# A change to a kernel

A Trainium2 kernel in raw Bass. Each change is traced through the code before it is run; then its result is given, and at the end why.

## The inputs

From the reference program:

~~~python
D_MODEL = 1024
BATCH = 1
SEQ = 512
DEPTH = 1
PLE_DIM = 256
D_MIX = D_MODEL
CONV_WIDTH = D_MIX // 2
CONV_HEADS = 8
POOL_WIDTH = D_MIX - CONV_WIDTH
POOL_WINDOWS = (2, 4, 8, 16)
POOL_GROUP = POOL_WIDTH // len(POOL_WINDOWS)
IN_PROJ_WIDTH = 3 * CONV_WIDTH + POOL_WIDTH
CONV_K = 3
PEER_HEADS = 8
PEER_QDIM = 256
PEER_HALF = PEER_QDIM // 2
N_KEYS = 128
N_EXPERTS = N_KEYS * N_KEYS
PEER_TOPK = 16
TOKEN_BLOCK = 128
EPS = 1e-6
DEPTH_2 = 2
CTX_LEN = 256
GRID_W = 64
N_MIXERS = 3
ROPE_BASE = 10000.0
BLOCK = 128
A_HEADS = 16
A_KV_HEADS = 4
A_GROUP = A_HEADS // A_KV_HEADS
A_HEAD_DIM = D_MODEL // A_HEADS
A_WIDTH = A_HEADS * A_HEAD_DIM
A_KV_WIDTH = A_KV_HEADS * A_HEAD_DIM
A_IN = 2 * A_WIDTH + 2 * A_KV_WIDTH
WINDOW = 128
B_HEADS = 16
B_NOPE = 64
B_ROPE = 32
B_V = 64
B_Q_LORA = D_MODEL // 2
B_KV_LORA = D_MODEL // 4
B_WIDTH = B_HEADS * B_V
B_IN = B_Q_LORA + B_KV_LORA + B_ROPE + B_WIDTH
C_INNER = 2 * D_MODEL
C_HEAD_DIM = 64
C_HEADS = C_INNER // C_HEAD_DIM
def setup_inputs(seed=0):
    out = dict(first_inputs(seed))
    for name, value in second_inputs(seed + 1).items():
        if name != "x":
            out[name + "_2"] = value
    return out
def setup_inputs(seed=0):
    import zlib
    import numpy as np
    out = dict(_drawn_inputs(seed))
    spreads = {}
    factors = {'g_ple': 7.696,
     'ctx_2': 3.675,
     'ada_b_2': 7.697,
     'norm_g_2': 8.0,
     'a_sink_2': 8.0,
     'b_q_norm_2': 8.0,
     'b_w_uq_2': 3.58,
     'b_kv_norm_2': 8.0}
    for name, (base, spread) in spreads.items():
        noise = np.random.default_rng([zlib.crc32(name.encode()), seed]).standard_normal(out[name].shape)
        drawn = base * np.exp(spread * noise) if base else spread * noise
        out[name] = __import__('jax').numpy.asarray(drawn.astype(out[name].dtype))
    for name, factor in factors.items():
        out[name] = (out[name] * factor).astype(out[name].dtype)
    return out
~~~

## The kernel

This version passes the check below. Parts that the changes do not touch are left out, as marked.

~~~python
import math
from collections import Counter
import numpy as np
import concourse.bass as bass
from concourse import mybir
from concourse.alu_op_type import AluOpType as ALU
# ... lines 7 to 12 stand in the diff
T = 512
NT = T // P
C = 256
TC = T + C
D = 1024
KC = D // P
EPS = 1e-6
POOL_WINDOWS = (2, 4, 8, 16)
PAD = max(POOL_WINDOWS) // 2
HEADS, TOPK, KEYS = 8, 16, 128
# ... lines 23 to 36 stand in the diff
BLOCK = 8
QUAD = 4
QUADS = N // QUAD
A_SCALE = 64 ** -0.5
B_SCALE = 96 ** -0.5
WINDOW = 128
MASKED = -1e30
SBUF_AT = 16512
# ... lines 45 to 48 left out
CONSTANTS = dict(ident=P, rot_a=P, rot_b=P, iota=P, mask=3 * P, cos_a=T, sin_a=T, cos_b=T, sin_b=T)
def columns(parts):
    at, out = 0, {}
# ... lines 52 to 75 left out
class Signals:
    def __init__(self, nc, known):
        self.nc, self.known = nc, known
        self.sems, self.count, self.value = {}, Counter(), {}
# ... lines 80 to 83 left out
    def tick(self, name, key, by=1):
        assert (name, key) not in self.value, (name, key)
        self.count[name] += by
        self.value[name, key] = self.count[name]
        return self.sem(name), by
    def at(self, name, key):
        value = self.known[name, key] if self.known else 1
        return self.sem(name), value
def write(nc, d, known):
    s = Signals(nc, known)
    tick, at = s.tick, s.at
    nc.alloc_sbuf_tensor("fence", [P, 92 * T], F32)
    arena = nc.alloc_sbuf_tensor_at("arena", [P, 92 * T], F32, offset=SBUF_AT)
    def area(first, *shape):
        flat = arena[:, first * T:first * T + math.prod(shape)]
        if len(shape) == 2:
            return flat.rearrange("p (a b) -> p a b", b=shape[1])
        if len(shape) == 3:
            return flat.rearrange("p (a b c) -> p a b c", b=shape[1], c=shape[2])
        return flat
    def columns_at(first, n):
        return arena[:, first:first + n]
    def rounded(name, first, *shape):
        return nc.alloc_sbuf_tensor_at(name, [P, *shape], F32R, offset=SBUF_AT + first * T * 4)[
            tuple(slice(None) for _ in range(len(shape) + 1))]
# ... lines 109 to 114 left out
    hh, hl = rounded("hidden_high", 38, DOWN_RING, N), rounded("hidden_low", 41, DOWN_RING, N)
    wh = [rounded(f"weights{i}_high", 64 + 4 * i, KC, P) for i in range(2)]
    wl = [rounded(f"weights{i}_low", 66 + 4 * i, KC, P) for i in range(2)]
    vec = nc.alloc_sbuf_tensor("vec", [P, N_VEC], F32)
    con = nc.alloc_sbuf_tensor("con", [P, N_CON], F32)
    ones = nc.alloc_sbuf_tensor("ones", [P, P], F32)
    eps = nc.alloc_sbuf_tensor("eps", [P, 2], F32)
    ada = nc.alloc_sbuf_tensor("ada", [P, 2, 3, KC, 2], F32)
    rstd = nc.alloc_sbuf_tensor("rstd", [P, T], F32)
    squares = [nc.alloc_sbuf_tensor(f"square{i}", [P, T], F32) for i in range(SQUARE_RING)]
    gathered = nc.alloc_sbuf_tensor("gathered", [P, T], F32)[:, :]
    fin_gain = nc.alloc_sbuf_tensor("fin_gain", [P, KC], F32)
    small = nc.alloc_sbuf_tensor("small", [P, 16, 8], F32)
    far_sink = nc.alloc_sbuf_tensor("far_sink", [P, 16], F32)
    psum = nc.alloc_psum_tensor("psum", [P, 8 * T], F32)
    bank = [psum[:, b * T:(b + 1) * T] for b in range(8)]
# ... lines 131 to 133 left out
    def K(name, rows=slice(0, P)):
# ... lines 135 to 137 left out
    win = [columns_at(first * T, T + 2 * PAD) for first in (41, 43)]
    pool_w, sub_keys, inv_count = area(80, 4, P), area(85, 16, KEYS), area(76, 4, T)
    pooled = area(72, 4, T)
    mix = area(24, KC, T)
    q = area(32, 16, T)
    idx = [area(82, NT, ENTRIES), area(83, NT, ENTRIES)]
    gate = area(84, NT, ENTRIES)
# ... lines 145 to 162 stand in the diff
    stage = [area(24, KEYS, STAGE), area(32, KEYS, STAGE)]
    iota = K("iota")
    hidden = area(10, HID_RING, N)
    weight = area(24, 2 * STAGES, BLOCK * STAGE)
    ada_w = [area(8 + 2 * j, D) for j in range(ADA_RING)]
    cond = area(12, 2, D)
# ... lines 169 to 171 left out
    choice_f, chosen, row_act, row_w = (columns_at(91 * T + i * P, P) for i in range(4))
# ... lines 173 to 180 left out
    v_rows = [area(36, TC), columns_at(36 * T + TC, TC)]
    a_go = area(76, KC, TC)
    tmp = area(90, T)
    qr = [columns_at(8 * T + c * TC, TC) for c in range(5)] + [columns_at(72 * T + c * TC, TC) for c in range(2)] + [
        columns_at(88 * T, TC)]
    prob = [columns_at(first * T, 641) for first in (36, 38, 46, 90)]
# ... lines 187 to 199 left out
    wq_at = (slice(0, 96), slice(96, 224))
    wq_v = [w[:, 0:896].rearrange("p (k n) -> p k n", n=224) for w in pair_w]
    wk_v = [w[:, 896:1152].rearrange("p (k n) -> p k n", n=128) for w in pair_w]
    b_prob = [columns_at(44 * T, TC), columns_at(44 * T + TC, TC), columns_at(60 * T, TC)]
    b_probt = [[area(first + 3 * half, TC // P, 2 * P) for half in range(2)] for first in (64, 10)]
    rope_rows = (slice(64, 96), slice(32, 64))
    head_rows = (slice(0, 96), slice(0, P))
# ... lines 207 to 222 left out
    def gain_of(name, c):
        of = {"mix": "g_mix", "ffn": "g_ffn", "ple": "g_ple", "final": "g_final", "out": "final_g", "b_cq": "q_norm",
              "b_ckv_x": "kv_norm", "b_ckv_ctx": "kv_norm"}
        if name in of:
            return V(of[name], c)
        if name == "a_x":
            return fin_gain[:, c:c + 1]
        layer, j = "ab".index(name[0]), int(name.endswith("ctx"))
# ... lines 231 to 240 left out
    def a_job(j):
        i, rest = divmod(j, 2 * (TC // P))
        return i, rest % 2, rest // 2
    def b_job(j):
        pair, rest = divmod(j, 2 * NT)
# ... lines 246 to 261 left out
    ROWS = []
    for n in range(ENTRIES + ROW_LAG):
        ROWS += [("u", n)] * (n < ENTRIES) + [("v", n - ROW_LAG)] * (n >= ROW_LAG)
    ROW_STEPS = [("job", j) for j in range(JOBS)] + [("up", n) for n in range(1, KEYS - UNDER_ROUTER)] + [
        ("down", e) for e in range(KEYS)]
    ROWS_AT = {step: [] for step in ROW_STEPS}
    LAST_ROWS = KEYS - 4
    used = rest = 0
    for step in ROW_STEPS:
# ... lines 271 to 275 left out
        else:
            rest = rest or len(ROWS) - used
            more = (n + 1) * rest // LAST_ROWS - n * rest // LAST_ROWS if n < LAST_ROWS else 0
        ROWS_AT[step] = list(range(used, used + more))
# ... lines 280 to 286 left out
    for at_step, step in enumerate(ROW_STEPS):
# ... lines 288 to 295 left out
    def tensor(PE):
# ... lines 297 to 400 left out
        def up_unit(i):
            if i >= 4:
                PE.wait_ge(*at("gelued", i - 4))
# ... lines 404 to 408 left out
        def keys_of(job):
            t, heads = job // 2, range(job % 2 * 4, job % 2 * 4 + 4)
            for i in range(2):
# ... lines 412 to 416 left out
                for n, head in enumerate(heads):
                    last = PE.matmul(bank[job % 2 * 2 + i][:, n * KEYS:(n + 1) * KEYS],
                                     q[:, head * 2 + i, t * P:(t + 1) * P], sub_keys[:, head * 2 + i, :], start=True, stop=True)
                last.then_inc(*tick("keyed", (job, i)))
        for n in range(UNDER_ROUTER):
# ... lines 422 to 424 left out
            if n - 2 in JOB_UNIT[:JOBS - 1]:
                keys_of(JOB_UNIT.index(n - 2) + 1)
        def scatter(i):
# ... lines 428 to 432 left out
            elif i == 0:
                PE.wait_ge(*at("entered", 2))
            for j in range(QUAD):
                last = PE.matmul(bank[b][:, j * KEYS:(j + 1) * KEYS], hot1[:, b * QUAD + j, :],
                                 hot0[:, b * QUAD + j, :], start=True, stop=True)
# ... lines 438 to 443 stand in the diff
            last.then_inc(*tick("turned", a))
        for n in range(1, KEYS - UNDER_ROUTER):
            up_unit(UNDER_ROUTER + n)
            for i in range(quads_before(n - 1), quads_before(n)):
                scatter(i)
        for e in range(KEYS):
            u = unit("down", e)
            w, r = u % 2, e % DOWN_RING
            PE.wait_ge(*at("weights", u))
            PE.wait_ge(*at("hidden_low", e))
            for n in range(KC):
                if e == 0 and n < 4:
                    PE.wait_ge(*at("staged", QUADS - 4 + n))
                elif e == 0:
                    PE.wait_ge(*at("gelued", KEYS - 8 + n))
# ... lines 459 to 488 left out
        def rope(key, dst, b, rows, rot):
            PE.matmul(bank[b][0:rows, 0:T], rot, dst[0:rows, 0:T], start=True, stop=True).then_inc(
                *tick("rotated", key))
# ... lines 492 to 593 left out
        def turn(key, j, probs, n):
            PE.wait_ge(*at("normed", (key, j)))
            if j:
                PE.wait_ge(*at("prob_t", (key, j - 1)))
            for b in range(n):
                last = PE.transpose(PT[:, b * P:(b + 1) * P], probs[j % PROBS][:, b * P:(b + 1) * P], K("ident"))
            last.then_inc(*tick("prob_turned", (key, j)))
        def a_weigh(i, piece):
# ... lines 602 to 608 left out
            for half in range(2):
# ... lines 610 to 619 left out
                else:
                    j = piece - 2
                    t0, t1 = max(0, j - 1), min(NT, j + 2)
                    cols = local[:, j * 3 * P + (t0 - j + 1) * P:j * 3 * P + (t1 - j + 1) * P]
# ... lines 624 to 743 left out
        def b_weigh(pair, two, piece):
# ... lines 745 to 748 left out
            for half in range(2):
                head = 2 * pair + half
# ... lines 751 to 755 left out
        for step in range(6):
# ... lines 757 to 782 left out
    def scalar(ACT):
        ACT.wait_ge(*at("filled", "eps"))
        def high_weights(u):
# ... lines 786 to 790 left out
            ACT.activation(wh[u % 2], slots[u % RING], AF.Copy).then_inc(*tick("weights_high", u))
# ... lines 792 to 798 left out
        def root(name):
            chunks, width, b = NORMS[name]
            ACT.wait_ge(*at("norm_sum", (name, chunks - 1)))
            bias = eps[:, 1:2] if name == "a_x" else eps[:, 0:1]
            scale = 1.0 / (EPS * chunks * P) if name == "final" else 1.0 / (chunks * P)
            ACT.activation(inverse[name][:, 0:width], bank[b][:, 0:width], AF.Sqrt, bias=bias, scale=scale).then_inc(
                *tick("rooted", name))
        def highs(name):
            for c in range(NORMS[name][0]):
                high = norm_parts(name)[0][:, c, :]
                ACT.wait_ge(*at("normed", (name, c)))
                if shift_of(name, c) is None:
                    ACT.activation(high, normed_at(name, c), AF.Copy).then_inc(*tick("high", (name, c)))
                else:
                    ACT.activation(high, normed_at(name, c), AF.Identity, bias=shift_of(name, c)).then_inc(
# ... lines 814 to 816 left out
        def high_part(name, k, src, high):
            ACT.activation(high, src, AF.Copy).then_inc(*tick("high", (name, k)))
# ... lines 819 to 827 left out
        for n in range(16):
# ... lines 829 to 834 left out
            if n % 2 == 0 and n < 12:
                ACT.wait_ge(*at("unit", u))
                ACT.activation(up[:, n, PAD:PAD + T] if n < 4 else z[:, (n - 4) // 2, :], bank[n % 4], AF.Copy).then_inc(
                    *tick(*taken(n)))
            if n % 2 == 0 and 6 <= n <= 12:
                c = (n - 6) // 2
                ACT.wait_ge(*at("z", c))
                ACT.activation(mix[:, c, :], z[:, c, :], AF.Copy, scale=V("conv_w", 4 + c)).then_inc(*tick("conv0", c))
        for g in range(4):
            ACT.wait_ge(*at("pool_sum", g))
            ACT.activation(mix[:, 4 + g, :], bank[4 + g], AF.Copy, scale=V("pool_scale", g)).then_inc(
# ... lines 846 to 862 left out
        for n in range(16):
# ... lines 864 to 866 left out
            if n % 2 == 0:
                ACT.wait_ge(*at("unit", u))
                ACT.activation(q[:, n, :], bank[n % 4], AF.Copy).then_inc(*tick("q_a", n))
        def one_hots(i):
# ... lines 871 to 874 left out
            for j in range(QUAD):
                t = PICKED + i * QUAD + j
                last = ACT.activation(hot1[:, b * QUAD + j, :], iota, AF.Square, bias=entry[1][:, t:t + 1], scale=-1.0)
            last.then_inc(*tick("distance", i))
            ACT.wait_ge(*at("distance", i))
            ACT.activation(group, group, AF.Relu, bias=ones[:, 0:1], scale=-1.0).then_inc(*tick("hot1_odd", i))
        def up_unit(i):
            u = unit("up", i)
            high_weights(u + 1)
            if i > UNDER_ROUTER:
# ... lines 885 to 894 stand in the diff
        for half in range(2):
# ... lines 896 to 904 stand in the diff
                ACT.wait_ge(*at("row_used", ROWS.index(("u", (g + 1) * GROUP - 1))))
                ACT.activation(part, part, AF.Gelu_apprx_tanh).then_inc(*tick("row_act", g))
# ... lines 907 to 913 stand in the diff
        def stage_gates(i):
            half, where = i // (STAGE // QUAD), i % (STAGE // QUAD)
            if where == 0 and half >= 2:
                ACT.wait_ge(*at(f"g_out{half % 2}", half - 2))
            ACT.wait_ge(*at("scattered", i))
            ACT.activation(stage[half % 2][:, :, where * QUAD:(where + 1) * QUAD],
                           bank[i % 4].rearrange("p (j k) -> p k j", j=QUAD), AF.Copy).then_inc(*tick("staged", i))
        def load_gates(block):
            if block >= 2:
                ACT.wait_ge(*at("weighted", (block - 1) * BLOCK - 1))
# ... lines 924 to 930 stand in the diff
            ACT.activation(entry[a][:, PICKED:T], bank[a][:, PICKED:T], AF.Copy).then_inc(*tick("entered", a))
        ACT.wait_ge(*at("entered", 1))
        for n in range(1, KEYS - UNDER_ROUTER):
            up_unit(UNDER_ROUTER + n)
            for i in range(quads_before(n - 1), quads_before(n)):
# ... lines 936 to 941 left out
        def hidden_high(e):
            if e >= DOWN_RING:
                ACT.wait_ge(*at("unit", unit("down", e - DOWN_RING)))
            ACT.wait_ge(*at("weighted", e))
            ACT.activation(hh[:, e % DOWN_RING, :], hidden[:, e % HID_RING, :], AF.Copy).then_inc(
# ... lines 947 to 993 left out
        for p in range(2):
# ... lines 995 to 998 left out
            ACT.activation(kt[:, p, 0:T], bank[(1, 5)[p]], AF.Copy).then_inc(*tick("kt", p))
        for p in range(2):
# ... lines 1001 to 1003 left out
            ACT.activation(v_rows[p][:, 0:T], bank[(2, 0)[p]], AF.Copy).then_inc(*tick("v_rows", p))
        def v_evict(p):
            ACT.wait_ge(*at("v_turned", p))
            ACT.activation(vt[:, :, p * P:(p + 1) * P], PT[:, 0:TC].rearrange("p (t v) -> p t v", v=P), AF.Copy).then_inc(
# ... lines 1008 to 1022 left out
        for i in range(8):
# ... lines 1024 to 1028 left out
            ACT.activation(qr[i][:, 0:T], bank[2 * (i % 4)], AF.Copy).then_inc(*tick("qr", i))
        ACT.activation(mask_r[:, 3 * P:4 * P], K("ident"), AF.Copy)
        ACT.activation(mask_r[:, 0:3 * P], K("mask"), AF.Copy).then_inc(*tick("mask_r", 0))
        def exponents(key, j, probs, lo, hi, scale, turned):
            sm = small[:, j % 16, :]
            ACT.wait_ge(*at("maxed", (key, j)))
            if turned >= 0:
                ACT.wait_ge(*at("prob_turned", (key, turned)))
            ACT.activation(probs[j % len(probs)][:, 0:hi - lo], SC[j % 2][:, lo:hi], AF.Exp, bias=sm[:, 1:2], scale=scale,
                           accum_out=sm[:, 2:3]).then_inc(*tick("exped", (key, j)))
# ... lines 1039 to 1097 left out
        for n in range(2):
# ... lines 1099 to 1102 left out
            ACT.activation(ckv[:, n, 0:T], bank[(0, 4)[n]], AF.Copy).then_inc(*tick("ckv", n))
# ... lines 1104 to 1109 left out
        for i in range(2):
            ACT.activation(kh[0][0:96, i, 0:T], bank[2][0:96, 0:T], AF.Copy).then_inc(*tick("kr_x", i))
        for n in range(4):
# ... lines 1113 to 1115 left out
            ACT.activation(cq[:, n, :], bank[B_BANKS[n]], AF.Copy).then_inc(*tick("cq", n))
# ... lines 1117 to 1139 left out
        for n in range(2 * (TC // P)):
            t, half = divmod(n, 2)
            ACT.wait_ge(*at("v_up", n))
            ACT.activation(vp[:, t, half * T:(half + 1) * T], bank[B_BANKS[n % 8]], AF.Copy).then_inc(*tick("vp", n))
        def project(pair, step):
            k, q = kh[pair % 2], qh[pair % 2]
            if step < 2:
                cols, n = (slice(0, T), T) if step == 0 else (slice(T, TC), C)
# ... lines 1148 to 1151 left out
                ACT.activation(k[64:P, 1, cols], bank[7][64:P, 0:n], AF.Copy).then_inc(*tick("k_head", (pair, step)))
            elif step % 2 == 0:
                i = step // 2 - 1
                ACT.wait_ge(*at("q_up", (pair, i)))
                ACT.activation(q[head_rows[i], i, :], bank[7][head_rows[i], :], AF.Copy).then_inc(*tick("qh", (pair, i)))
        def b_exponents(j):
            exponents("b", j, b_prob, 0, TC, B_SCALE, j - PROBS)
        def b_turn(j):
# ... lines 1160 to 1163 left out
            ACT.activation(b_probt[t // 2][half][:, :, t % 2 * P:(t % 2 + 1) * P],
                           PT[:, 0:TC].rearrange("p (n c) -> p n c", c=P), AF.Copy).then_inc(*tick("prob_t", ("b", j)))
        for step in range(6):
# ... lines 1167 to 1189 left out
    def vector(DVE):
        DVE.wait_ge(*at("vec_loaded", 0))
        def low_weights(u):
# ... lines 1193 to 1195 left out
            DVE.tensor_tensor(wl[u % 2], slots[u % RING], wh[u % 2].bitcast(F32), ALU.subtract).then_inc(
                *tick("weights", u))
        def invert(name):
            one = inverse[name][:, 0:NORMS[name][1]]
            DVE.wait_ge(*at("rooted", name))
            DVE.reciprocal(one, one).then_inc(*tick("rstd", name))
            DVE.wait_ge(*at("rstd", name))
        def normalise_chunk(name, c):
            DVE.scalar_tensor_tensor(normed_at(name, c), norm_src[name][:, c, :], gain_of(name, c),
                                     inverse[name][:, 0:NORMS[name][1]], ALU.mult, ALU.mult).then_inc(
                                         *tick("normed", (name, c)))
        def norm(name):
            def low_part(c):
# ... lines 1209 to 1211 left out
                DVE.scalar_tensor_tensor(low, normed_at(name, c), 0.0 if shift is None else shift, high.bitcast(F32),
                                         ALU.add, ALU.subtract).then_inc(*tick("low", (name, c)))
# ... lines 1214 to 1221 left out
        def low_part(name, k, src, high, low):
            DVE.wait_ge(*at("high", (name, k)))
            DVE.tensor_tensor(low, src, high.bitcast(F32), ALU.subtract).then_inc(*tick("low", (name, k)))
        def step(key, inst):
            inst.then_inc(*tick("step", key))
            DVE.wait_ge(*at("step", key))
        def modulate(u):
            for j in ADA_AT[u]:
                DVE.wait_ge(*at(f"ada{j % ADA_RING}_in", j))
                for i in range(2):
                    if j and i == 0:
                        DVE.wait_ge(*at("ada_used", (j - 1, 0)))
                    DVE.scalar_tensor_tensor(ada_w[j % ADA_RING] if i else spent, ada_w[j % ADA_RING], 1.0,
                                             cond[:, i, :], ALU.mult, ALU.mult,
                                             accum_out=ada_v[:, 2 * j + i:2 * j + i + 1]).then_inc(
# ... lines 1237 to 1241 left out
        for n in range(16):
# ... lines 1243 to 1249 left out
            elif n % 2 and n < 12:
# ... lines 1251 to 1253 left out
                DVE.tensor_tensor(z[:, c, :], bank[n % 4], z[:, c, :], ALU.mult).then_inc(*tick(*taken(n)))
            elif n >= 8 and n % 2 == 0:
# ... lines 1256 to 1258 left out
                step(("conv1", c), DVE.scalar_tensor_tensor(y[:, 1:T], z[:, c, 0:T - 1], V("conv_w", c), y[:, 1:T],
                                                            ALU.mult, ALU.add))
                DVE.scalar_tensor_tensor(y[:, 0:T - 1], z[:, c, 1:T], V("conv_w", 8 + c), y[:, 0:T - 1],
                                         ALU.mult, ALU.add).then_inc(*tick("conv2", c))
            if n >= 12:
# ... lines 1264 to 1266 left out
                DVE.tensor_tensor(mix[:, c, :], bank[n % 4], mix[:, c, :], ALU.mult).then_inc(*tick(*taken(n)))
# ... lines 1268 to 1271 left out
        for n in range(8):
# ... lines 1273 to 1276 left out
            DVE.tensor_tensor(h[:, n, :], bank[n % 4], h[:, n, :], ALU.add).then_inc(*tick("mixed_in", n))
# ... lines 1278 to 1280 left out
        norm("ffn")
        for n in range(16):
            u = unit("w_q", n)
            if n:
                low_weights(u + 1)
            modulate(u)
# ... lines 1287 to 1371 stand in the diff
            DVE.wait_ge(*at(f"row{j % ROW_RING}_in", j))
            if table == "u":
                if entry == 0:
                    DVE.wait_ge(*at("x_rows", 1))
                DVE.scalar_tensor_tensor(one, one, 1.0, x_rows, ALU.mult, ALU.mult,
                                         accum_out=row_act[:, entry:entry + 1]).then_inc(*tick("row_used", j))
                return
            group = slice(entry, entry + GROUP)
            if entry % GROUP == 0:
                if entry == 0:
                    DVE.wait_ge(*at("gated", 1))
                DVE.wait_ge(*at("row_act", entry // GROUP))
                DVE.tensor_tensor(row_w[:, group], row_act[:, group], gate[:, 0, group], ALU.mult).then_inc(
                    *tick("row_w", entry // GROUP))
                DVE.wait_ge(*at("row_w", entry // GROUP))
            weight_of = row_w[:, entry:entry + 1]
            if entry == 0:
                DVE.tensor_scalar(row_acc, one, weight_of, None, ALU.mult).then_inc(*tick("row_used", j))
            else:
# ... lines 1391 to 1403 stand in the diff
            first = PICKED + i * QUAD
            if i >= 4:
                DVE.wait_ge(*at("scattered", i - 4))
            if i % 2 == 0:
                wide = entry[1][:, first:first + QUAD].rearrange("p (j o) -> p j o", o=1).to_broadcast([P, QUAD, KEYS])
                DVE.tensor_tensor(hot1[:, b * QUAD:(b + 1) * QUAD, :], keys, wide, ALU.is_equal).then_inc(
                    *tick("hot1_even", i))
            for j in range(QUAD):
                t = first + j
                last = DVE.tensor_scalar(hot0[:, b * QUAD + j, :], iota, entry[0][:, t:t + 1], entry[2][:, t:t + 1],
                                         ALU.is_equal, ALU.mult)
            last.then_inc(*tick("hot0", i))
        DVE.wait_ge(*at("entered", 2))
        for n in range(1, KEYS - UNDER_ROUTER):
# ... lines 1418 to 1420 left out
            for j in ROWS_AT["up", n]:
                use_row(j)
        def hidden_low(e):
            DVE.wait_ge(*at("weighted", e))
            DVE.wait_ge(*at("hidden_high", e))
            DVE.tensor_tensor(hl[:, e % DOWN_RING, :], hidden[:, e % HID_RING, :],
                              hh[:, e % DOWN_RING, :].bitcast(F32), ALU.subtract).then_inc(*tick("hidden_low", e))
        hidden_low(0)
        for e in range(KEYS):
# ... lines 1430 to 1432 left out
            for j in ROWS_AT["down", e]:
                use_row(j)
        for n in range(KC):
            DVE.wait_ge(*at("summed_down", n))
            DVE.tensor_tensor(h[:, n, :], bank[n], h[:, n, :], ALU.add).then_inc(*tick("peer_added", n))
        DVE.wait_ge(*at("ada_used", (47, 1)))
        biased = ada_v.rearrange("p (a j) -> p a j", j=2)
        step("biased", DVE.tensor_tensor(biased, biased, ada_b.rearrange("p (a o) -> p a o", o=1).to_broadcast([P, 48, 2]),
                                         ALU.add))
        ng = vec[:, VEC["norm_g"][0]:VEC["norm_g"][0] + 16].rearrange("p (l c) -> p l c", c=KC)
        for j in range(2):
            for layer in range(2):
                gain = ada[:, layer, 1, :, j]
                DVE.scalar_tensor_tensor(gain, gain, 1.0, ng[:, layer, :], ALU.add, ALU.mult).then_inc(
# ... lines 1447 to 1449 left out
        step("fin_gain", DVE.tensor_tensor(fin_gain[:, :], ada[:, 0, 1, :, 0], vec[:, first:first + KC], ALU.mult))
        sinks = vec[:, VEC["sink"][0]:VEC["sink"][0] + 16]
        step("far_sink", DVE.tensor_scalar(far_sink[:, :], sinks, 1.0 / A_SCALE, None, ALU.mult))
# ... lines 1453 to 1455 left out
        for n in range(KC):
# ... lines 1457 to 1460 left out
            DVE.tensor_tensor(sig[n % 2], sig[n % 2], bank[4 + n % 4], ALU.mult).then_inc(*tick("ple_gated", n))
            DVE.wait_ge(*at("ple_gated", n))
            DVE.tensor_tensor(h[:, n, :], h[:, n, :], sig[n % 2], ALU.add).then_inc(*tick("ple_added", n))
# ... lines 1464 to 1468 left out
        def rope(key, dst, b, rows, cos, sin, rotated=None):
            DVE.wait_ge(*at("rotated", rotated or key))
            DVE.tensor_tensor(tmp[rows, 0:T], bank[b][rows, 0:T], sin, ALU.mult).then_inc(*tick("rope_sin", key))
            step(("rope_cos", key), DVE.tensor_tensor(dst[rows, 0:T], dst[rows, 0:T], cos, ALU.mult))
            DVE.tensor_tensor(dst[rows, 0:T], dst[rows, 0:T], tmp[rows, 0:T], ALU.add).then_inc(*tick("roped", key))
            DVE.wait_ge(*at("roped", key))
# ... lines 1475 to 1502 left out
        def maxima(key, j, lo, hi, scale, sink=None, scored=None):
            sc, sm = SC[j % 2], small[:, j % 16, :]
            DVE.wait_ge(*at("scored", (key, j if scored is None else scored)))
# ... lines 1506 to 1508 left out
            DVE.tensor_scalar(sm[:, 1:2], sm[:, 0:1], -scale, None, ALU.mult).then_inc(*tick("maxed", (key, j)))
        def normalise(key, j, probs, n):
            pr, sm = probs[j % len(probs)], small[:, j % 16, :]
            DVE.wait_ge(*at("exped", (key, j)))
            step(("inverse", key, j), DVE.reciprocal(sm[:, 3:4], sm[:, 2:3]))
            DVE.tensor_scalar(pr[:, 0:n], pr[:, 0:n], sm[:, 3:4], None, ALU.mult).then_inc(*tick("normed", (key, j)))
# ... lines 1515 to 1520 left out
        def a_gates(i, part):
# ... lines 1522 to 1525 left out
            DVE.tensor_tensor(go, bank[6][:, 0:n], go, ALU.mult).then_inc(*tick("a_gated", (i, part)))
# ... lines 1527 to 1547 left out
        def context_out(n, b):
# ... lines 1549 to 1552 left out
            DVE.scalar_tensor_tensor(ctx[:, n, :], bank[b][:, C:2 * C], gain, ctx[:, n, :],
                                     ALU.mult, ALU.add).then_inc(*tick("a_ctx_out", n))
        def x_out(n, b):
            DVE.wait_ge(*at("unit", unit("a_out", n)))
            DVE.scalar_tensor_tensor(h[:, n, :], bank[b], ada[:, 0, 2, n, 0:1], h[:, n, :], ALU.mult, ALU.add).then_inc(
# ... lines 1558 to 1578 left out
        for i in range(2):
            context_sum(u, 3, kh[0][0:96, i, T:TC], slice(0, 96)).then_inc(*tick("kr_ctx", i))
# ... lines 1581 to 1603 left out
        def b_gates(pair):
            gx = b_go[:, pair, 0:T]
            DVE.wait_ge(*at("weighed", ("b", pair, 1)))
            DVE.tensor_tensor(gx, bank[6], gx, ALU.mult).then_inc(*tick("b_gated", pair))
# ... lines 1608 to 1627 left out
        for n in range(KC):
# ... lines 1629 to 1631 left out
            DVE.scalar_tensor_tensor(h[:, n, :], bank[b], ada[:, 1, 2, n, 0:1], h[:, n, :], ALU.mult, ALU.add).then_inc(
# ... lines 1633 to 1635 left out
    def gpsimd(POOL):
# ... lines 1637 to 1639 left out
        def gather(name, c):
# ... lines 1641 to 1648 left out
            POOL.tensor_tensor(total, square(name, 0) if c == 1 else total, square(name, c), ALU.add).then_inc(
# ... lines 1650 to 1654 left out
        for g, w in enumerate(POOL_WINDOWS):
            POOL.wait_ge(*at(*taken(g)))
            src, span, have = up[:, g, :], 1, T + 2 * PAD
            while span < w:
                dst = win[int(math.log2(span)) % 2]
                have -= span
                POOL.tensor_tensor(dst[:, 0:have], src[:, 0:have], src[:, span:span + have], ALU.add).then_inc(
# ... lines 1662 to 1665 left out
            POOL.tensor_tensor(pooled[:, g, :], src[:, lo:lo + T], inv_count[:, g, :], ALU.mult).then_inc(
                *tick("window", (g, "mean")))
            POOL.wait_ge(*at("window", (g, "mean")))
            POOL.tensor_tensor(pooled[:, g, :], pooled[:, g, :], up[:, g, PAD:PAD + T], ALU.subtract).then_inc(
# ... lines 1670 to 1672 left out
        def fetch_row(j):
            if j >= len(ROWS):
                return
            if j >= ROW_RING:
                POOL.wait_ge(*at("row_used", j - ROW_RING))
            table, entry = ROWS[j]
            POOL.indirect_dma_start(rows[j % ROW_RING], None, d[f"{table}_rows"], bass.IndirectOffsetOnAxis(
                ap=chosen[:, entry:entry + 1].bitcast(U32), axis=0)).then_inc(*tick(f"row{j % ROW_RING}_in", j, 16))
        for i in range(UNDER_ROUTER + 1):
            u = unit("up", i) + 1
# ... lines 1683 to 1692 stand in the diff
            one = hidden[:, e % HID_RING, :].rearrange("p (s t) -> p s t", t=STAGE)
            block = weight[:, e // BLOCK % 2 * STAGES:(e // BLOCK % 2 + 1) * STAGES, :]
            gates = block.rearrange("p s (e t) -> p s e t", t=STAGE)[:, :, e % BLOCK, :]
            POOL.wait_ge(*at(f"hidden{e % HID_RING}_in", e))
            POOL.wait_ge(*at(f"g{e // BLOCK % 2}_in", e // BLOCK))
            POOL.tensor_tensor(one, one, gates, ALU.mult).then_inc(*tick("weighted", e))
        for kind, n in ROW_STEPS[JOBS:]:
# ... lines 1700 to 1704 left out
            for j in ROWS_AT[kind, n]:
                fetch_row(j + ROW_RING)
# ... lines 1707 to 1716 left out
    def sync(SP):
        def load_unit(u):
            if RING <= u < N_UNITS:
                SP.wait_ge(*low_done(u - RING))
            if unit("down") <= u < unit("ple"):
                e = u - unit("down")
                SP.dma_start(slots[u % RING].rearrange("p k n -> p (k n)"), d["v_rows"][e * P:(e + 1) * P, :]).then_inc(
                    *tick(f"slot{u % RING}_loaded", u, 16))
            elif u < N_UNITS:
                at_u = u if u < unit("down") else u - KEYS
                SP.dma_start(slots[u % RING], d["stream"][at_u, :, :, :]).then_inc(
                    *tick(f"slot{u % RING}_loaded", u, 16))
        def load(name, key, dst, src):
            SP.dma_start(dst, src).then_inc(*tick(name, key, 16))
        for c in range(4):
            load(f"x{c}_loaded", 0, h[:, 2 * c:2 * c + 2, :], d["x"][:, 2 * c:2 * c + 2, :])
        load_unit(0)
        load("vec_loaded", 0, vec[:, :], d["vectors"])
        load_unit(1)
        load("cond_loaded", 0, cond, d["cond"])
        def load_ada(j):
            if j >= ADA_RING:
                SP.wait_ge(*at("ada_used", (j - ADA_RING, 1)))
            load(f"ada{j % ADA_RING}_in", j, ada_w[j % ADA_RING], d["ada_w"][j, :, :])
        for j in range(ADA_RING):
# ... lines 1742 to 1744 left out
        load("inv_count_loaded", 0, inv_count, d["inv_count"])
        load("pool_w_loaded", 0, pool_w, d["pool_w"])
        load("con_loaded", 0, con[:, :], d["constants"])
        load("sub_keys_loaded", 0, sub_keys, d["sub_keys"])
        for u in range(unit("up")):
            load_unit(u + RING)
            for j in ADA_AT[u]:
                if j + ADA_RING < 48:
                    load_ada(j + ADA_RING)
        load_unit(unit("up") + RING)
# ... lines 1755 to 1766 stand in the diff
            store_hidden(UNDER_ROUTER + n)
            for part in range(STAGES):
                last = (part + 1) * (STAGE // QUAD) - 1
                if quads_before(n - 1) <= last < quads_before(n):
                    SP.wait_ge(*at("staged", last))
                    load(f"g_out{part % 2}", part, d["G"][part, :, :, :], stage[part % 2])
            if n == KEYS - UNDER_ROUTER - LAST_UPS + 2:
                for part in (0, 1):
                    SP.wait_ge(*at(f"g_out{part}", STAGES - 2 + part))
                for e in range(HID_RING):
                    load_hidden(e)
        load("ple_loaded", 0, ple_w, d["ple_w"])
        load("emb_loaded", 0, emb, d["p"])
        for e in range(KEYS):
            load_unit(unit("down", e) + RING + 1)
            if e + HID_RING < KEYS:
                load_hidden(e + HID_RING)
        SP.wait_ge(*at("weighted", KEYS - 1))
        load("ctx_loaded", 0, ctx, d["ctx"])
        for u in range(unit("ple") + RING + 1, unit("a_k") + RING + 1):
            load_unit(u)
        for u in range(unit("a_k") + RING + 1, unit("b_gate", 7) + RING + 1):
            load_unit(u)
            if u == unit("b_gate") + RING:
                SP.wait_ge(*at("normed", ("b_ckv_ctx", 1)))
                load("wv_loaded", 0, wv, d["wv"])
        for pair in range(8):
            if pair >= 2:
                SP.wait_ge(*at("q_up", (pair - 2, 1)))
            load(f"pair{pair % 2}_loaded", pair, pair_w[pair % 2], d["pair_w"][pair, :, :])
        for u in range(unit("b_gate", 7) + RING + 1, N_UNITS):
            load_unit(u)
        for i in range(4):
            SP.wait_ge(*at("normed", ("out", 2 * i + 1)))
            load(f"out{i}_written", 0, d["out"][:, 2 * i:2 * i + 2, :], xn[:, 2 * i:2 * i + 2, :])
        for i in range(4):
            SP.wait_ge(*at(f"out{i}_written", 0))
# ... lines 1804 to 1831 left out
        at = CON[name][0]
# ... lines 1833 to 1838 left out
    put("iota", np.tile(np.arange(P, dtype=np.float32), (P, 1)))
# ... lines 1840 to 1851 left out
def kernel(**inputs):
# ... lines 1853 to 1904 left out
    def build(known):
# ... lines 1906 to 1908 left out
        d["hidden"] = nc.dram_tensor("hidden", (KEYS, P, N), F32, kind="Internal").ap()
# ... lines 1910 to 1916 left out
~~~

## The check

Each version is built for the chip and then run in the instruction-level simulator with its race detector on. The run must end, and the outputs must be finite and agree with the reference within bounds. A version can fail by a data race, a semaphore race, a deadlock, NaN or inf, wrong values, a read of memory that it has not written, or a refusal by the build. The simulator fills memory that was never written with NaN and refuses most reads of bytes that still belong to an earlier tile. The race detector takes semaphore waits and drains, with what follows from them, as order. Queue order serves between TensorE's matmuls and transposes, except in the row-tile case below; on another engine it does not order a compute instruction's write after an earlier compute instruction's read, whatever the distance. It also counts as data races, when nothing orders them, two engines on one PSUM bank and 32-partition quadrant, reads included; two matmuls from different row tiles of one tiling mode into one bank and quadrant; and two Pool instructions in which different Q7 cores both read or both write the same 16 partitions, the cores being counted from each operand's start partition. A wait on an engine's compute instruction covers its earlier compute instructions. Most reads of SBUF or PSUM bytes last written under another tensor's name are refused, padding included.

## Change 1, to the kernel above

~~~diff
--- before.py
+++ after.py
@@ -7,6 +7,7 @@
 F32 = mybir.dt.float32
 F32R = mybir.dt.float32r
 U32 = mybir.dt.uint32
+BF16 = mybir.dt.bfloat16
 AF = mybir.ActivationFunctionType
 AX = mybir.AxisListType
 P = 128
@@ -23,14 +24,15 @@
 ENTRIES = HEADS * TOPK
 RING = 4
 JOBS = 2 * NT
-JOB_UNIT = [0, 8, 17, 29, 41, 53, 65, 77, 88]
+JOB_UNIT = [0, 8, 17, 26, 38, 51, 63, 76, 88]
 UNDER_ROUTER = JOB_UNIT[-1]
 LAST_UPS = 8
-HID_RING, DOWN_RING, ROW_RING, ADA_RING = 4, 3, 4, 2
+HID_RING, DOWN_RING, ROW_RING, ADA_RING, OUT_RING = 4, 3, 4, 2, 3
 PICKED = P
 N = T - PICKED
 GROUP = 8
-JOB_ROWS = [0, 0, 6, 10, 10, 10, 10, 10]
+JOB_ROWS = [0, 0, 0, 13, 13, 13, 13, 14]
+PLACES = 14
 ROW_LAG = sum(JOB_ROWS) + 6
 STAGE = 32
 STAGES = N // STAGE
@@ -145,18 +147,20 @@
     scr = area(26, 2, NT, KEYS)
     cand = area(28, NT, TOPK * TOPK)
     scr2 = area(30, NT, TOPK * TOPK)
-    eq = area(76, NT * TOPK, TOPK)
+    eq = nc.alloc_sbuf_tensor_at("eq", [P, NT, TOPK, TOPK], BF16, offset=SBUF_AT + 76 * T * 4)[:, :, :, :]
+    iota16 = nc.alloc_sbuf_tensor("iota16", [P, TOPK], BF16)[:, :]
     misc = arena[:, 78 * T:80 * T]
     val = misc[:, 0:128].rearrange("p (s t k) -> p s t k", s=2, t=NT)
-    ind = misc[:, 128:256].rearrange("p (s t k) -> p s t k", s=2, t=NT)
-    indf = misc[:, 256:384].rearrange("p (s t k) -> p s t k", s=2, t=NT)
+    ind = [misc[:, a:a + 128].rearrange("p (s t k) -> p s t k", s=2, t=NT) for a in (128, 256)]
+    indf = nc.alloc_sbuf_tensor_at("indf", [P, 2, NT, TOPK], BF16, offset=SBUF_AT + (78 * T + 704) * 4)[:, :, :, :]
     top = misc[:, 384:448].rearrange("p (t k) -> p t k", t=NT)
     pos = misc[:, 448:512].rearrange("p (t k) -> p t k", t=NT)
     ab = misc[:, 512:640].rearrange("p (s t k) -> p s t k", s=2, t=NT)
-    abf = misc[:, 640:768].rearrange("p (s t k) -> p s t k", s=2, t=NT)
+    abf = nc.alloc_sbuf_tensor_at("abf", [P, 2, NT, TOPK], BF16, offset=SBUF_AT + (78 * T + 640) * 4)[:, :, :, :]
     ex = [misc[:, 768 + 64 * i:832 + 64 * i].rearrange("p (t k) -> p t k", t=NT) for i in range(2)]
-    tot = misc[:, 896:900]
-    gelued = [area(8 + i, N) for i in range(2)]
+    tot = [misc[:, 896 + 4 * i:900 + 4 * i] for i in range(2)]
+    less = misc[:, 904:908]
+    gelued = [columns_at(8 * T, N), columns_at(8 * T + N, N), columns_at(13 * T, N)]
     entry = [area(40, T), area(41, T), area(42, T)]
     hot1 = area(43, 16, KEYS)
     hot0 = area(76, 16, KEYS)
@@ -438,6 +442,7 @@
             last.then_inc(*tick("scattered", i))
         up_unit(UNDER_ROUTER)
         PE.wait_ge(*at("gated", JOBS - 1))
+        PE.wait_ge(*at("picked", (JOBS - 1, 1)))
         for a, src in enumerate((idx[0], idx[1], gate)):
             for t in range(PICKED // P, NT):
                 last = PE.transpose(bank[a][:, t * P:(t + 1) * P], src[:, t, :], K("ident"))
@@ -885,10 +890,10 @@
                 for g in range(quads_before(i - UNDER_ROUTER - 1), quads_before(i - UNDER_ROUTER)):
                     if g % 2:
                         one_hots(g)
-            if i >= 2:
-                ACT.wait_ge(*at(f"hidden_out{i % 2}", i - 2))
+            if i >= OUT_RING:
+                ACT.wait_ge(*at(f"hidden_out{i % OUT_RING}", i - OUT_RING))
             ACT.wait_ge(*at("unit", u))
-            ACT.activation(gelued[i % 2], bank[4 + i % 4][:, 0:N], AF.Gelu_apprx_tanh).then_inc(*tick("gelued", i))
+            ACT.activation(gelued[i % OUT_RING], bank[4 + i % 4][:, 0:N], AF.Gelu_apprx_tanh).then_inc(*tick("gelued", i))
         ACT.wait_ge(*at("q_v", 15))
         ACT.wait_ge(*at("q_a", 14))
         ACT.wait_ge(*at("ada_used", (47, 1)))
@@ -896,9 +901,14 @@
             ACT.wait_ge(*at("x_turned", half))
             ACT.activation(x_rows[0:PICKED, half * T:(half + 1) * T], bank[6 + half][0:PICKED, :], AF.Copy).then_inc(
                 *tick("x_rows", half))
-        def exponents_of(job):
-            ACT.wait_ge(*at("lowered", job))
-            ACT.activation(ex[job % 2], ex[job % 2], AF.Exp).then_inc(*tick("ex", job))
+        def finish_job(job):
+            ACT.wait_ge(*at("ab", job))
+            for t in range(NT):
+                last = ACT.activation(ex[job % 2][:, t, :], top[:, t, :], AF.Exp, bias=less[:, t:t + 1],
+                                      accum_out=tot[job % 2][:, t:t + 1])
+            last.then_inc(*tick("ex", job))
+            ACT.activation(indf, ind[job % 2].bitcast(U32), AF.Copy)
+            ACT.activation(abf, ab.bitcast(U32), AF.Copy).then_inc(*tick("floats", job))
         def gelu_rows(step):
             for g in GELU_AT.get(step, []):
                 part = row_act[:, g * GROUP:(g + 1) * GROUP]
@@ -907,7 +917,7 @@
         for n in range(UNDER_ROUTER):
             if n in JOB_UNIT[1:]:
                 job = JOB_UNIT.index(n)
-                exponents_of(job - 1)
+                finish_job(job - 1)
             up_unit(n)
             if n in JOB_UNIT[1:]:
                 gelu_rows(("job", job))
@@ -924,7 +934,7 @@
             ACT.dma_start(weight[:, block % 2 * STAGES:(block % 2 + 1) * STAGES, :],
                           d["G"][:, :, block * BLOCK:(block + 1) * BLOCK, :].rearrange("s p e t -> p s (e t)")).then_inc(
                               *tick(f"g{block % 2}_in", block, 16))
-        exponents_of(JOBS - 1)
+        finish_job(JOBS - 1)
         up_unit(UNDER_ROUTER)
         for a in range(3):
             ACT.wait_ge(*at("turned", a))
@@ -1287,85 +1297,95 @@
             if n % 2:
                 DVE.wait_ge(*at("unit", u))
                 DVE.tensor_copy(q[:, n, :], bank[n % 4]).then_inc(*tick("q_v", n))
-        def finish_gates(job):
-            t, cols = job // 2, slice(job % 2 * 64, job % 2 * 64 + 64)
-            e = ex[job % 2]
-            DVE.wait_ge(*at("ex", job))
-            step(("tot", job), DVE.tensor_reduce(tot, e, AX.X, ALU.add))
-            step(("rtot", job), DVE.reciprocal(tot, tot))
-            DVE.tensor_tensor(gate[:, t, cols].rearrange("p (n k) -> p n k", k=TOPK), e,
-                              tot.rearrange("p (t o) -> p t o", o=1).to_broadcast([P, NT, TOPK]), ALU.mult).then_inc(
-                                  *tick("gated", job))
-            DVE.wait_ge(*at("gated", job))
         def route(job):
             tile, cols = job // 2, slice(job % 2 * 64, job % 2 * 64 + 64)
             score = [bank[job % 2 * 2 + i].rearrange("p (t k) -> p t k", t=NT) for i in range(2)]
-            rows_left = list(ROWS_AT["job", job])
-            def rest(key, inst, at_least=0):
-                inst.then_inc(*tick("step", key))
-                if len(rows_left) > at_least:
-                    use_row(rows_left.pop(0))
-                DVE.wait_ge(*at("step", key))
+            number = ind[job % 2]
             for i in range(2):
                 DVE.wait_ge(*at("keyed", (job, i)))
                 for t in range(NT):
                     last = DVE.max(val[:, i, t, 0:8], score[i][:, t, :])
-            rest(("val", job), last, 11)
+            rest(("val", job), last)
             for i in range(2):
                 for t in range(NT):
                     last = DVE.match_replace(scr[:, i, t, :], val[:, i, t, 0:8], score[i][:, t, :], -3e38)
-            rest(("scr", job), last, 10)
+            rest(("scr", job), last)
             for i in range(2):
                 for t in range(NT):
                     DVE.max(val[:, i, t, 8:16], scr[:, i, t, :])
-                    last = DVE.max_index(ind[:, i, t, 0:8].bitcast(U32), val[:, i, t, 0:8], score[i][:, t, :])
+                    last = DVE.max_index(number[:, i, t, 0:8].bitcast(U32), val[:, i, t, 0:8], score[i][:, t, :])
                 last.then_inc(*tick("found", (job, i)))
-            if len(rows_left) > 9:
-                use_row(rows_left.pop(0))
+            use_rows_due(job)
             DVE.wait_ge(*at("found", (job, 1)))
             if job:
-                finish_gates(job - 1)
+                pick(job - 1)
             for i in range(2):
                 for t in range(NT):
-                    DVE.max_index(ind[:, i, t, 8:16].bitcast(U32), val[:, i, t, 8:16], scr[:, i, t, :])
+                    DVE.max_index(number[:, i, t, 8:16].bitcast(U32), val[:, i, t, 8:16], scr[:, i, t, :])
             for t in range(NT):
                 last = DVE.tensor_tensor(
                     cand[:, t, :].rearrange("p (a b) -> p a b", a=TOPK),
                     val[:, 0, t, :].rearrange("p (a o) -> p a o", o=1).to_broadcast([P, TOPK, TOPK]),
                     val[:, 1, t, :].rearrange("p (o b) -> p o b", o=1).to_broadcast([P, TOPK, TOPK]), ALU.add)
-            rest(("cand", job), last, 8)
-            DVE.tensor_copy(indf, ind.bitcast(U32))
+            rest(("cand", job), last)
             for t in range(NT):
                 last = DVE.max(top[:, t, 0:8], cand[:, t, :])
-            rest(("top", job), last, 7)
+            rest(("top", job), last)
             for t in range(NT):
                 last = DVE.match_replace(scr2[:, t, :], top[:, t, 0:8], cand[:, t, :], -3e38)
-            rest(("scr2", job), last, 6)
+            rest(("scr2", job), last)
             for t in range(NT):
                 DVE.max(top[:, t, 8:16], scr2[:, t, :])
                 last = DVE.max_index(pos[:, t, 0:8].bitcast(U32), top[:, t, 0:8], cand[:, t, :])
-            rest(("top2", job), last, 5)
+            rest(("top2", job), last)
             for t in range(NT):
                 last = DVE.max_index(pos[:, t, 8:16].bitcast(U32), top[:, t, 8:16], scr2[:, t, :])
-            rest(("pos", job), last, 4)
-            DVE.tensor_tensor(ex[job % 2], top, top[:, :, 0:1].to_broadcast([P, NT, TOPK]), ALU.subtract).then_inc(
-                *tick("lowered", job))
+            rest(("pos", job), last)
+            DVE.tensor_scalar(less.rearrange("p (t o) -> p t o", o=1), top[:, :, 0:1], -1.0, None, ALU.mult)
             DVE.tensor_scalar(ab[:, 0, :, :].bitcast(U32), pos.bitcast(U32), 4, None, ALU.logical_shift_right)
-            rest(("ab", job), DVE.tensor_scalar(ab[:, 1, :, :].bitcast(U32), pos.bitcast(U32), 15, None,
-                                                ALU.bitwise_and), 3)
-            rest(("abf", job), DVE.tensor_copy(abf, ab.bitcast(U32)), 2)
-            iota16 = iota[:, 0:TOPK].rearrange("p (o a) -> p o a", o=1).to_broadcast([P, NT * TOPK, TOPK])
+            DVE.tensor_scalar(ab[:, 1, :, :].bitcast(U32), pos.bitcast(U32), 15, None, ALU.bitwise_and).then_inc(
+                *tick("ab", job))
+            use_rows_due(job)
+        def pick(job):
+            tile, cols = job // 2, slice(job % 2 * 64, job % 2 * 64 + 64)
+            DVE.wait_ge(*at("ex", job))
+            DVE.reciprocal(tot[job % 2], tot[job % 2]).then_inc(*tick("step", ("rtot", job)))
+            use_rows_due(job + 1)
+            DVE.wait_ge(*at("step", ("rtot", job)))
+            for t in range(NT):
+                head = job % 2 * 4 + t
+                last = DVE.tensor_scalar(gate[:, tile, head * TOPK:(head + 1) * TOPK], ex[job % 2][:, t, :],
+                                         tot[job % 2][:, t:t + 1], None, ALU.mult)
+            last.then_inc(*tick("gated", job))
+            DVE.wait_ge(*at("floats", job))
             for i in range(2):
-                place = abf[:, i, :, :].rearrange("p t (k o) -> p (t k) o", o=1).to_broadcast([P, NT * TOPK, TOPK])
-                step(("eq", job, i), DVE.tensor_tensor(eq, iota16, place, ALU.is_equal))
-                for t in range(NT):
-                    e = eq[:, t * TOPK:(t + 1) * TOPK, :]
-                    last = DVE.tensor_tensor(
-                        e, e, indf[:, i, t, :].rearrange("p (o a) -> p o a", o=1).to_broadcast([P, TOPK, TOPK]), ALU.mult)
-                rest(("picked", job, i), last, 1 - i)
-                step(("idx", job, i), DVE.tensor_reduce(
-                    idx[i][:, tile, cols].rearrange("p (n k) -> p n k", k=TOPK),
-                    eq.rearrange("p (t k) a -> p t k a", t=NT), AX.X, ALU.add))
+                place = abf[:, i, :, :].rearrange("p t (k o) -> p t k o", o=1).to_broadcast([P, NT, TOPK, TOPK])
+                number = indf[:, i, :, :].rearrange("p t (o a) -> p t o a", o=1).to_broadcast([P, NT, TOPK, TOPK])
+                nth = iota16.rearrange("p (o u a) -> p o u a", o=1, u=1).to_broadcast([P, NT, TOPK, TOPK])
+                DVE.tensor_tensor(eq, nth, place, ALU.is_equal).then_inc(*tick("step", ("eq", job, i)))
+                use_rows_due(job + 1)
+                DVE.wait_ge(*at("step", ("eq", job, i)))
+                DVE.tensor_tensor(eq, eq, number, ALU.mult).then_inc(*tick("step", ("picked", job, i)))
+                use_rows_due(job + 1)
+                DVE.wait_ge(*at("step", ("picked", job, i)))
+                DVE.tensor_reduce(idx[i][:, tile, cols].rearrange("p (n k) -> p n k", k=TOPK), eq, AX.X, ALU.add).then_inc(
+                    *tick("picked", (job, i)))
+                DVE.wait_ge(*at("picked", (job, i)))
+            if job == 1:
+                step("choice", DVE.scalar_tensor_tensor(choice_f, idx[0][:, 0, :], float(KEYS), idx[1][:, 0, :],
+                                                        ALU.mult, ALU.add))
+                DVE.tensor_copy(chosen.bitcast(U32), choice_f).then_inc(*tick("chosen", 0))
+        places = Counter()
+        def use_rows_due(job):
+            if job < JOBS:
+                n, of = places[job], len(ROWS_AT["job", job])
+                for k in range(n * of // PLACES, (n + 1) * of // PLACES):
+                    use_row(ROWS_AT["job", job][k])
+                places[job] += 1
+        def rest(key, inst):
+            inst.then_inc(*tick("step", key))
+            use_rows_due(key[1])
+            DVE.wait_ge(*at("step", key))
         def use_row(j):
             table, entry = ROWS[j]
             one = rows[j % ROW_RING]
@@ -1391,13 +1411,10 @@
                 DVE.wait_ge(*at("row_used", ROWS.index(("v", entry - 1))))
                 DVE.scalar_tensor_tensor(row_acc, one, weight_of, row_acc, ALU.mult, ALU.add).then_inc(
                     *tick("row_used", j))
+        step("iota16", DVE.tensor_copy(iota16, iota[:, 0:TOPK]))
         for job in range(JOBS):
             route(job)
-            if job == 1:
-                step("choice", DVE.scalar_tensor_tensor(choice_f, idx[0][:, 0, :], float(KEYS), idx[1][:, 0, :],
-                                                        ALU.mult, ALU.add))
-                DVE.tensor_copy(chosen.bitcast(U32), choice_f).then_inc(*tick("chosen", 0))
-        finish_gates(JOBS - 1)
+        pick(JOBS - 1)
         keys = iota.rearrange("p (o k) -> p o k", o=1).to_broadcast([P, QUAD, KEYS])
         def one_hots(i):
             b = i % 4
@@ -1683,10 +1700,10 @@
             POOL.wait_ge(*at("weights_high", u))
             POOL.tensor_tensor(wl[u % 2], slots[u % RING], wh[u % 2].bitcast(F32), ALU.subtract).then_inc(
                 *tick("weights_pool", u))
-            if i == JOB_UNIT[2] + 1:
+            if i == JOB_UNIT[2] + 6:
                 POOL.wait_ge(*at("chosen", 0))
-            if JOB_UNIT[2] + 1 <= i < JOB_UNIT[2] + 1 + ROW_RING:
-                fetch_row(i - JOB_UNIT[2] - 1)
+            if JOB_UNIT[2] + 6 <= i < JOB_UNIT[2] + 6 + ROW_RING:
+                fetch_row(i - JOB_UNIT[2] - 6)
             for row in FETCH_AT.get(i, []):
                 fetch_row(row + ROW_RING)
         def weigh_hidden(e):
@@ -1755,12 +1772,12 @@
         def load_hidden(e):
             if e >= HID_RING:
                 SP.wait_ge(*at("hidden_low", e - HID_RING))
-            SP.wait_ge(*at(f"hidden_out{e % 2}", e))
+            SP.wait_ge(*at(f"hidden_out{e % OUT_RING}", e))
             load(f"hidden{e % HID_RING}_in", e, hidden[:, e % HID_RING, :], d["hidden"][e, :, :])
         def store_hidden(i):
             load_unit(unit("up", i) + RING + 1)
             SP.wait_ge(*at("gelued", i))
-            load(f"hidden_out{i % 2}", i, d["hidden"][i, :, :], gelued[i % 2])
+            load(f"hidden_out{i % OUT_RING}", i, d["hidden"][i, :, :], gelued[i % OUT_RING])
         for i in range(UNDER_ROUTER + 1):
             store_hidden(i)
         for n in range(1, KEYS - UNDER_ROUTER):
~~~

### Trace

1. Hunks in order.
   - Constants: BF16; JOB_UNIT, JOB_ROWS (sum 56 to 66, so ROW_LAG goes from 62 to 72), OUT_RING = 3, PLACES = 14.
   - Buffers: `eq`, `indf` and `abf` become bf16 tensors laid over the arena; `iota16` is new; `ind` and `tot` are doubled; `less` is new; `gelued` gets three slots.
   - PE adds a wait on `picked`.
   - ACT: `gelued` ring of 3; `finish_job` replaces `exponents_of`.
   - DVE: `finish_gates` goes, `pick` and `use_rows_due` come, and an `iota16` copy stands before the jobs.
   - POOL: first row fetch moves to JOB_UNIT[2] + 6.
   - SP: `hidden_out` by OUT_RING.

2. Layout of `misc`, in words from 78T. `val` is 0-128, `ind` 128-256 and 256-384, `top` 384-448, `pos` 448-512, `ab` 512-640. `abf` holds 128 bf16 (64 words) at 640-704, `indf` 704-768, `ex` 768-896, `tot` 896-904, `less` 904-908. Nothing overlaps. `eq` holds 4·16·16 = 1024 bf16, 2048 bytes, which is 76T to 77T. The new names are written and read under those names only. Later `hot0 = area(76, 16, KEYS)` is written as arena before it is read as arena. `iota16` adds 32 bytes; the total cannot be formed, because N_VEC and SQUARE_RING are not printed.

3. `gelued`: 8T to 8T+384, 8T+384 to 8T+768, and 13T to 13T+384. `hidden = area(10, HID_RING, N)` is 4·384 = 1536 words, 10T to 13T, so it ends where the third slot begins. `cond = area(12, 2, D)` does cover 13T. ACT waits `at("ada_used", (47, 1))` before the up units, after the last read of `cond`. Where `x_rows`, `row_acc` and `rows` lie is left out; only one T remains below 14T if they start there.

4. `gelued` ring. Unit 0 uses slot 0 and `hidden_out0`; unit 3 waits `hidden_out0` for 0; unit 127 uses slot 1 and waits for 124. Store i+3 follows `gelued` i+3, which followed completion of store i, so each semaphore has one DMA in flight. `load_hidden(e)` waits on `hidden_out{e % OUT_RING}`, the name that `store_hidden` ticks.

5. Does ACT read settled bytes in `finish_job`? `less`, `ab` 0 and `ab` 1 are issued after `pos` was waited, and the tick `ab` stands on the last; a wait covers the earlier DVE instructions, `ind` 8:16 included. `bias=less` is minus the row maximum, so Exp gives exp(top − max), and `accum_out` gives the four sums that the reduction made before.

6. Reuse. `top`, `pos` and `less` are rewritten in route(job+1) after `pick(job)` has waited `ex` and `floats`. `indf` and `abf` are rewritten by ACT after `ab` of job+1, which DVE issues after `pick(job)` read them. `ex[job % 2]` and `tot[job % 2]` return at job+2, behind `ab` of job+2. `ind[0]` is rewritten in route(2) before pick(1), but after pick(0) waited `floats` 0. Each reuse has a wait behind it.

7. `pick`. Reciprocal, step wait, then four gate writes: job 3, t = 2 gives head 6, columns 96-112 of tile 1, the same as `cols` 64-128 by n. `eq` is waited before the product, the product before the reduction, and `picked` before `eq` is written again. Indices 0..127 and 0/1 are exact in bf16, and the reduction writes fp32, so no value is lost. `number` has steps (16, 0, 1), three free dimensions; the Trainium skill's page on scalar operands calls this instruction's layout three 3-D patterns, and its SBUF page counts partitions apart from the element steps, so the operand fits.

8. PE now waits both. `gated` 7 precedes the `idx` reductions, and `PE.wait_ge(*at("picked", (JOBS - 1, 1)))` orders the transposes of `idx[0]` and `idx[1]`. `choice_f` in pick(1) reads `idx` after the wait on `picked` (1, 1).

9. Places. route calls val, scr, found (3), pick gives rtot, eq, picked, eq, picked (5), then cand, top, scr2, top2, pos, ab (6): 14. Job 0 has 9 calls and no rows. Job 3 with 13 rows: place 0 uses none, place 1 uses row 0, place 13 the last. Job 7 with 14 rows uses one at each. All 66 are used, all of them `u` rows because `v` starts after 72.

10. Can rows deadlock? `chosen` now comes in pick(1), inside route(2), whose row count is 0. That needs `ex` 1 and `floats` 1, from ACT at n = 17, which needs only `ab` 1. POOL waits for `chosen` at i = 23 and fetches rows 0..3 at 23..26; route(2) needs `keyed` 2, issued by PE at n = 10. No cycle there.

11. ACT at n = 38 waits `ab` 3, behind rows 0..11. Row 11 is fetched with row 7's FETCH_AT entry, after row 7 is used. POOL iteration i needs ACT up_unit(i), so that entry must be at most 37. The lines building FETCH_AT and GELU_AT are left out; row 7 is about the middle of a window from 26 to 37. Rows inside pick(3) need ACT at n = 38, and POOL iteration 38 itself comes after it. No cycle shows in the printed lines.

12. The new early read: `step("iota16", DVE.tensor_copy(iota16, iota[:, 0:TOPK]))` stands before `route(0)`. `con` is written by the DMA `con_loaded`. Formerly DVE's first printed read of `iota` was the `eq` of job 0, behind `keyed` (0, 1). If DVE knows of `con_loaded` only through PE's keyed matmuls, this copy races. The printed waits before it end at `unit` of w_q 15 and `q_v`; none names `con_loaded`. The wait that made the old read safe lies in left-out lines, either earlier in DVE or in PE. The printed code does not decide it, so it stays open.

13. Weighing. Buffers, reuse, arithmetic, the place count and the `picked` wait all hold on the printed lines. The riskiest new access is the `iota16` copy, whose ordering after `con_loaded` no printed line closes. If it fails, a data race would be met there first; behind it stand the unseen fetch schedule and the 13T slot. `picked`, `floats`, `ab` and `ex` close other new accesses. The forecast is a pass, with a data race as the main alternative.

Verdict before the run: it passes the check (chance of passing: 68 in 100).

### Result

The version passed the check. It also gave the right result on a Trainium2 chip.

## Why change 1 passed

A near version produced NaN or inf:

~~~text
NonfiniteError: psum has 8192 nan elements, 16.666666666666664%
~~~

From that version to this one:

~~~diff
--- before.py
+++ after.py
@@ -443,4 +443,5 @@
         up_unit(UNDER_ROUTER)
         PE.wait_ge(*at("gated", JOBS - 1))
+        PE.wait_ge(*at("picked", (JOBS - 1, 1)))
         for a, src in enumerate((idx[0], idx[1], gate)):
             for t in range(PICKED // P, NT):
@@ -1368,6 +1369,7 @@
                 use_rows_due(job + 1)
                 DVE.wait_ge(*at("step", ("picked", job, i)))
-                step(("idx", job, i), DVE.tensor_reduce(
-                    idx[i][:, tile, cols].rearrange("p (n k) -> p n k", k=TOPK), eq, AX.X, ALU.add))
+                DVE.tensor_reduce(idx[i][:, tile, cols].rearrange("p (n k) -> p n k", k=TOPK), eq, AX.X, ALU.add).then_inc(
+                    *tick("picked", (job, i)))
+                DVE.wait_ge(*at("picked", (job, i)))
             if job == 1:
                 step("choice", DVE.scalar_tensor_tensor(choice_f, idx[0][:, 0, :], float(KEYS), idx[1][:, 0, :],
~~~

The weak place is the PE transposes of `idx[0]` and `idx[1]`. In the kernel before the change, `finish_gates(JOBS - 1)` ran after the last `idx` reduction had been waited on DVE, so `gated` of job 7 also covered `idx`. Now `pick` ticks `gated` first and reduces into `idx` afterwards, so `PE.wait_ge(*at("gated", JOBS - 1))` says nothing of job 7's `idx`. The added `PE.wait_ge(*at("picked", (JOBS - 1, 1)))` covers it: the second reduction ticks that key, and a wait covers DVE's earlier instructions, the first reduction included.

The near version lacks that wait, and its reductions tick `step`. Its message counts 8192 NaN in psum, 16.67%, hence 49152 elements: 128 partitions by 384 columns, the `bank[a][:, PICKED:T]` that ACT copies into `entry`. The 8192 are 64 by 128, job 7's 64 columns of tile 3, turned. So PE transposed a half tile not yet written, likely that of `idx[0]`; the message does not say which bank.

The deciding rule comes from the check: only semaphore waits and drains, with what follows from them, order PE after DVE. The unwritten bytes show as NaN by the simulator's fill.

The trace in hindsight. The forecast was right. Step 8 decided it: "`gated` 7 precedes the `idx` reductions", closed by the `picked` wait. Step 13 nevertheless ranked the `iota16` copy as the riskiest access. Step 12 is false in "The printed waits before it end at `unit` of w_q 15 and `q_v`": on DVE `q_v` is a tick on the copy into `q`, and the printed wait there is `unit`. Steps 3, 11 and 12 rested on left-out lines (where the rows lie, `FETCH_AT`, the `con_loaded` wait), and row 7 being "about the middle of a window" in step 11 was a guess. The pass settles for this check that the `iota16` copy does not race, that the 13T slot is safe and that the fetch schedule does not hang.

To carry over. When a change moves a semaphore tick ahead of writes it used to follow, list every consumer that waits on it, and check that each one that touches the bytes of those writes is now also ordered after the last of them.
